# Query and key sum-of-squares in the gated-delta section: row-form matmuls, an SBUF staging tile and a transpose back, with new entries in the shared task schedule

A Trainium2 kernel in raw Bass, reviewed for correctness before it was run.

## The reference

~~~python
import math
import jax
import jax.numpy as jnp
from jax import lax
import numpy as np
D_MODEL = 1024
BATCH = 1
SEQ = 512
DEPTH = 1
FOX_HEADS = 4
FOX_HEAD_DIM = D_MODEL // 16
RET_HEADS = 4
RET_HEAD_DIM = D_MODEL // 16
GDN_HEADS = 4
GDN_HEAD_DIM = D_MODEL // 8
FOX_WIDTH = FOX_HEADS * FOX_HEAD_DIM
RET_WIDTH = RET_HEADS * RET_HEAD_DIM
GDN_WIDTH = GDN_HEADS * GDN_HEAD_DIM
D_MIX = FOX_WIDTH + RET_WIDTH + GDN_WIDTH
Q_BLOCK = 128
RET_CHUNK = 128
GDN_CHUNK = 64
CONV_WIDTH = 4
RET_ANGLE_BASE = 10000.0
N_GROUPS = 4
EXPERTS_PER_GROUP = 8
TOP_K_EXPERTS = 2
EXPERT_FF = D_MODEL // 4
NORM_EPS = 1e-6
IN_SPLITS = (FOX_WIDTH, FOX_WIDTH, FOX_WIDTH, FOX_HEADS,
             RET_WIDTH, RET_WIDTH, RET_WIDTH, RET_WIDTH,
             GDN_WIDTH, GDN_WIDTH, GDN_WIDTH, GDN_WIDTH, GDN_HEADS, GDN_HEADS)
D_IN = sum(IN_SPLITS)
kernel_name = "hybrid_fox_retnet_gdn_hmoe"
F32 = jnp.float32
def rms_norm(x, w):
    xf = x.astype(F32)
    y = xf * lax.rsqrt(jnp.mean(xf * xf, axis=-1, keepdims=True) + NORM_EPS)
    return (y * w.astype(F32)).astype(x.dtype)
def head_rms(t):
    return t * lax.rsqrt(jnp.mean(t * t, axis=-1, keepdims=True) + NORM_EPS)
def l2_normalize(t):
    return t * lax.rsqrt(jnp.sum(t * t, axis=-1, keepdims=True) + NORM_EPS)
def split_columns(y):
    cuts = np.cumsum(IN_SPLITS)[:-1].tolist()
    return jnp.split(y, cuts, axis=-1)
def to_heads(t, n_heads):
    b, s, _ = t.shape
    return t.reshape(b, s, n_heads, -1).transpose(0, 2, 1, 3)
def merge_heads(t):
    b, h, s, d = t.shape
    return t.transpose(0, 2, 1, 3).reshape(b, s, h * d)
def rotary(t, pos):
    d = t.shape[-1]
    inv = 1.0 / (RET_ANGLE_BASE ** jnp.linspace(0.0, 1.0, d // 2, dtype=F32))
    ang = pos[:, None] * inv[None, :]
    cos, sin = jnp.cos(ang), jnp.sin(ang)
    t1, t2 = t[..., : d // 2], t[..., d // 2:]
    return jnp.concatenate([t1 * cos - t2 * sin, t1 * sin + t2 * cos], axis=-1)
def fox_attention(q, k, v, log_f):
    b, h, s, d = q.shape
    scale = d ** -0.5
    c = jnp.cumsum(log_f, axis=-1)
    nb = s // Q_BLOCK
    qb = q.reshape(b, h, nb, Q_BLOCK, d).transpose(2, 0, 1, 3, 4)
    cb = c.reshape(b, h, nb, Q_BLOCK).transpose(2, 0, 1, 3)
    kpos = jnp.arange(s)
    def one_block(args):
        q_blk, c_blk, i = args
        logits = jnp.einsum("bhqd,bhkd->bhqk", q_blk, k) * scale + c_blk[..., None] - c[..., None, :]
        qpos = i * Q_BLOCK + jnp.arange(Q_BLOCK)
        logits = jnp.where(kpos[None, :] <= qpos[:, None], logits, -jnp.inf)
        p = jax.nn.softmax(logits, axis=-1)
        return jnp.einsum("bhqk,bhkd->bhqd", p, v)
    o = lax.map(one_block, (qb, cb, jnp.arange(nb)))
    return o.transpose(1, 2, 0, 3, 4).reshape(b, h, s, d)
def retention(q, k, v):
    b, h, s, dk = q.shape
    dv = v.shape[-1]
    C = RET_CHUNK
    n = s // C
    log_g = jnp.log1p(-jnp.exp2(-5.0 - jnp.arange(h, dtype=F32)))
    idx = jnp.arange(C, dtype=F32)
    rel = idx[:, None] - idx[None, :]
    dmat = jnp.where(rel[None] >= 0, jnp.exp(jnp.maximum(rel, 0.0)[None] * log_g[:, None, None]), 0.0)
    qc = q.reshape(b, h, n, C, dk)
    kc = k.reshape(b, h, n, C, dk)
    vc = v.reshape(b, h, n, C, dv)
    scores = jnp.einsum("bhnid,bhnjd->bhnij", qc, kc) * dmat[None, :, None]
    o_intra = jnp.einsum("bhnij,bhnjv->bhniv", scores, vc)
    k_w = kc * jnp.exp((C - 1 - idx)[None, :] * log_g[:, None])[None, :, None, :, None]
    chunk_kv = jnp.einsum("bhncd,bhncv->nbhdv", k_w, vc)
    chunk_decay = jnp.exp(C * log_g)[None, :, None, None]
    def step(state, kv):
        return state * chunk_decay + kv, state
    _, s_prev = lax.scan(step, jnp.zeros((b, h, dk, dv), F32), chunk_kv)
    q_w = qc * jnp.exp((idx + 1.0)[None, :] * log_g[:, None])[None, :, None, :, None]
    o_inter = jnp.einsum("bhncd,nbhdv->bhncv", q_w, s_prev)
    return (o_intra + o_inter).reshape(b, h, s, dv)
def causal_depthwise_conv(x, w):
    kw, ch = w.shape
    return lax.conv_general_dilated(
        x, w[:, None, :].astype(x.dtype), window_strides=(1,), padding=[(kw - 1, 0)],
        dimension_numbers=("NWC", "WIO", "NWC"), feature_group_count=ch)
def gated_delta_rule(q, k, v, g, beta):
    b, h, s, dk = q.shape
    dv = v.shape[-1]
    C = GDN_CHUNK
    n = s // C
    qc = (q * dk ** -0.5).reshape(b, h, n, C, dk)
    kc = k.reshape(b, h, n, C, dk)
    vc = v.reshape(b, h, n, C, dv)
    gc = jnp.cumsum(g.reshape(b, h, n, C), axis=-1)
    bc = beta.reshape(b, h, n, C, 1)
    idx = jnp.arange(C)
    incl = idx[:, None] >= idx[None, :]
    strict = idx[:, None] > idx[None, :]
    diff = gc[..., :, None] - gc[..., None, :]
    decay = jnp.where(incl, jnp.exp(jnp.where(incl, diff, 0.0)), 0.0)
    kb = kc * bc
    lower = jnp.where(strict, jnp.einsum("bhnid,bhnjd->bhnij", kb, kc) * decay, 0.0)
    a_mat = lower + jnp.eye(C, dtype=F32)
    rhs = jnp.concatenate([vc * bc, kb * jnp.exp(gc)[..., None]], axis=-1)
    sol = lax.linalg.triangular_solve(a_mat, rhs, left_side=True, lower=True, unit_diagonal=True)
    u0, w = sol[..., :dv], sol[..., dv:]
    attn = jnp.where(incl, jnp.einsum("bhnid,bhnjd->bhnij", qc, kc) * decay, 0.0)
    g_last = gc[..., -1]
    q_g = qc * jnp.exp(gc)[..., None]
    k_tail = kc * jnp.exp(g_last[..., None] - gc)[..., None]
    xs = (jnp.moveaxis(u0, 2, 0), jnp.moveaxis(w, 2, 0), jnp.moveaxis(attn, 2, 0),
          jnp.moveaxis(q_g, 2, 0), jnp.moveaxis(k_tail, 2, 0), jnp.moveaxis(g_last, 2, 0))
    def step(state, inp):
        u0_i, w_i, attn_i, q_i, k_i, gl_i = inp
        u = u0_i - jnp.einsum("bhcd,bhdv->bhcv", w_i, state)
        o = jnp.einsum("bhcd,bhdv->bhcv", q_i, state) + jnp.einsum("bhij,bhjv->bhiv", attn_i, u)
        state = state * jnp.exp(gl_i)[..., None, None] + jnp.einsum("bhcd,bhcv->bhdv", k_i, u)
        return state, o
    _, o = lax.scan(step, jnp.zeros((b, h, dk, dv), F32), xs)
    return jnp.moveaxis(o, 0, 2).reshape(b, h, s, dv)
def hybrid_mixer(h, w_in, fox_forget_bias, gdn_conv_w, gdn_a_log, gdn_dt_bias, gdn_norm_w, w_out):
    b, s, _ = h.shape
    y = jnp.einsum("bsd,dn->bsn", h, w_in)
    fq, fk, fv, ff, rq, rk, rv, rg, gq, gk, gv, gz, ga, gb = split_columns(y)
    log_f = jax.nn.log_sigmoid(ff.astype(F32) + fox_forget_bias.astype(F32)).transpose(0, 2, 1)
    o_fox = fox_attention(to_heads(fq, FOX_HEADS).astype(F32), to_heads(fk, FOX_HEADS).astype(F32),
                          to_heads(fv, FOX_HEADS).astype(F32), log_f)
    o_fox = merge_heads(o_fox)
    pos = jnp.arange(s, dtype=F32)
    rq_h = rotary(to_heads(rq, RET_HEADS).astype(F32), pos)
    rk_h = rotary(to_heads(rk, RET_HEADS).astype(F32), pos) * RET_HEAD_DIM ** -0.5
    o_ret = retention(rq_h, rk_h, to_heads(rv, RET_HEADS).astype(F32))
    o_ret = merge_heads(head_rms(o_ret)) * jax.nn.silu(rg.astype(F32))
    qkv = jnp.concatenate([gq, gk, gv], axis=-1).astype(F32)
    qkv = jax.nn.silu(causal_depthwise_conv(qkv, gdn_conv_w.astype(F32)))
    cq, ck, cv = jnp.split(qkv, [GDN_WIDTH, 2 * GDN_WIDTH], axis=-1)
    log_a = -jnp.exp(gdn_a_log.astype(F32)) * jax.nn.softplus(ga.astype(F32) + gdn_dt_bias.astype(F32))
    beta = jax.nn.sigmoid(gb.astype(F32))
    o_gdn = gated_delta_rule(l2_normalize(to_heads(cq, GDN_HEADS)), l2_normalize(to_heads(ck, GDN_HEADS)),
                             to_heads(cv, GDN_HEADS), log_a.transpose(0, 2, 1), beta.transpose(0, 2, 1))
    o_gdn = merge_heads(head_rms(o_gdn) * gdn_norm_w.astype(F32)) * jax.nn.silu(gz.astype(F32))
    mix = jnp.concatenate([o_fox, o_ret, o_gdn], axis=-1).astype(h.dtype)
    return jnp.einsum("bsm,md->bsd", mix, w_out).astype(h.dtype)
def hier_moe(h, rg_w, rg_b, re_w, re_b, w1, w3, w2):
    b, s, d = h.shape
    t = h.reshape(b * s, d)
    n_exp = N_GROUPS * EXPERTS_PER_GROUP
    grp_prob = jax.nn.softmax(jnp.einsum("td,dg->tg", t, rg_w).astype(F32) + rg_b.astype(F32), axis=-1)
    grp_p, grp_idx = lax.top_k(grp_prob, 1)
    exp_logits = jnp.einsum("td,dn->tn", t, re_w).astype(F32).reshape(-1, N_GROUPS, EXPERTS_PER_GROUP)
    exp_logits = exp_logits + re_b.astype(F32)
    sel = jnp.take_along_axis(exp_logits, grp_idx[:, :, None], axis=1)[:, 0]
    exp_p, exp_idx = lax.top_k(jax.nn.softmax(sel, axis=-1), TOP_K_EXPERTS)
    gate_w = grp_p * exp_p / jnp.sum(exp_p, axis=-1, keepdims=True)
    flat = grp_idx * EXPERTS_PER_GROUP + exp_idx
    gates = jnp.einsum("tk,tkn->tn", gate_w, jax.nn.one_hot(flat, n_exp, dtype=F32))
    gates = gates.reshape(-1, N_GROUPS, EXPERTS_PER_GROUP)
    out = jnp.zeros((t.shape[0], d), F32)
    for gi in range(N_GROUPS):
        a = jnp.einsum("td,edf->tef", t, w1[gi]).astype(F32)
        u = jnp.einsum("td,edf->tef", t, w3[gi]).astype(F32)
        hid = jax.nn.silu(a) * u * gates[:, gi, :, None]
        out = out + jnp.einsum("tef,efd->td", hid, w2[gi].astype(F32))
    return out.reshape(b, s, d).astype(h.dtype)
def setup_inputs(seed: int = 0) -> dict:
    key = jax.random.key(seed)
    ks = jax.random.split(key, 20)
    def nrm(k, shape, scale):
        return scale * jax.random.normal(k, shape, F32)
    x = jax.random.normal(ks[0], (BATCH, SEQ, D_MODEL), F32)
    norm1_w = 1.0 + nrm(ks[1], (DEPTH, D_MODEL), 0.02)
    w_in = nrm(ks[2], (DEPTH, D_MODEL, D_IN), D_MODEL ** -0.5)
    fox_forget_bias = jnp.linspace(1.0, 5.0, FOX_HEADS, dtype=F32)[None, :] + nrm(ks[3], (DEPTH, FOX_HEADS), 0.1)
    gdn_conv_w = nrm(ks[4], (DEPTH, CONV_WIDTH, 3 * GDN_WIDTH), CONV_WIDTH ** -0.5)
    gdn_a_log = jnp.log(jax.random.uniform(ks[5], (DEPTH, GDN_HEADS), F32, 1.0, 16.0))
    dt = jnp.exp(jax.random.uniform(ks[6], (DEPTH, GDN_HEADS), F32, math.log(1e-3), math.log(0.1)))
    gdn_dt_bias = dt + jnp.log(-jnp.expm1(-dt))
    gdn_norm_w = 1.0 + nrm(ks[7], (DEPTH, GDN_HEAD_DIM), 0.02)
    w_out = nrm(ks[8], (DEPTH, D_MIX, D_MODEL), D_MIX ** -0.5)
    norm2_w = 1.0 + nrm(ks[9], (DEPTH, D_MODEL), 0.02)
    router_group_w = nrm(ks[10], (DEPTH, D_MODEL, N_GROUPS), D_MODEL ** -0.5)
    router_group_b = nrm(ks[11], (DEPTH, N_GROUPS), 0.01)
    router_expert_w = nrm(ks[12], (DEPTH, D_MODEL, N_GROUPS * EXPERTS_PER_GROUP), D_MODEL ** -0.5)
    router_expert_b = nrm(ks[13], (DEPTH, N_GROUPS, EXPERTS_PER_GROUP), 0.01)
    expert_w1 = nrm(ks[14], (DEPTH, N_GROUPS, EXPERTS_PER_GROUP, D_MODEL, EXPERT_FF), D_MODEL ** -0.5)
    expert_w3 = nrm(ks[15], (DEPTH, N_GROUPS, EXPERTS_PER_GROUP, D_MODEL, EXPERT_FF), D_MODEL ** -0.5)
    expert_w2 = nrm(ks[16], (DEPTH, N_GROUPS, EXPERTS_PER_GROUP, EXPERT_FF, D_MODEL), EXPERT_FF ** -0.5)
    final_norm_w = 1.0 + nrm(ks[17], (D_MODEL,), 0.02)
    return {"x": x, "norm1_w": norm1_w, "w_in": w_in, "fox_forget_bias": fox_forget_bias,
            "gdn_conv_w": gdn_conv_w, "gdn_a_log": gdn_a_log, "gdn_dt_bias": gdn_dt_bias,
            "gdn_norm_w": gdn_norm_w, "w_out": w_out, "norm2_w": norm2_w,
            "router_group_w": router_group_w, "router_group_b": router_group_b,
            "router_expert_w": router_expert_w, "router_expert_b": router_expert_b,
            "expert_w1": expert_w1, "expert_w3": expert_w3, "expert_w2": expert_w2,
            "final_norm_w": final_norm_w}
def reference(x, norm1_w, w_in, fox_forget_bias, gdn_conv_w, gdn_a_log, gdn_dt_bias, gdn_norm_w,
              w_out, norm2_w, router_group_w, router_group_b, router_expert_w, router_expert_b,
              expert_w1, expert_w3, expert_w2, final_norm_w):
    for l in range(DEPTH):
        h = rms_norm(x, norm1_w[l])
        x = x + hybrid_mixer(h, w_in[l], fox_forget_bias[l], gdn_conv_w[l], gdn_a_log[l],
                             gdn_dt_bias[l], gdn_norm_w[l], w_out[l])
        h = rms_norm(x, norm2_w[l])
        x = x + hier_moe(h, router_group_w[l], router_group_b[l], router_expert_w[l], router_expert_b[l],
                         expert_w1[l], expert_w3[l], expert_w2[l])
    return rms_norm(x, final_norm_w)
_drawn_inputs = setup_inputs
def setup_inputs(seed=0):
    import zlib
    import numpy as np
    out = dict(_drawn_inputs(seed))
    spreads = {}
    factors = {'gdn_norm_w': 3.372,
     'router_group_b': 15.118,
     'router_expert_b': 13.492,
     'final_norm_w': 8.255,
     'norm2_w': 3.113}
    for name, (base, spread) in spreads.items():
        noise = np.random.default_rng([zlib.crc32(name.encode()), seed]).standard_normal(out[name].shape)
        drawn = base * np.exp(spread * noise) if base else spread * noise
        out[name] = jnp.asarray(drawn.astype(out[name].dtype))
    for name, factor in factors.items():
        out[name] = (out[name] * factor).astype(out[name].dtype)
    return out
~~~

## The kernel before

This version passed the check below.

Parts that the change does not touch are left out, as marked.

~~~python
from contextlib import ExitStack
import math
import numpy as np
import concourse.bass as bass
from concourse import mybir
F32 = mybir.dt.float32
F32R = mybir.dt.float32r
BF16 = mybir.dt.bfloat16
I32 = mybir.dt.int32
U32 = mybir.dt.uint32
ACT = mybir.ActivationFunctionType
ALU = mybir.AluOpType
AX_X = mybir.AxisListType.X
P = 128
D = 1024
S = 512
T = S // P
KC = D // P
HK = KC // 2
NH = 4
HD = 64
GW = NH * P
EPS = 1e-6
NG = 4
EG = 8
NE = NG * EG
FF = 256
CAP = 64
PAIRS = NE // 2
NEG = -1e30
LEVELS = 6
HB = P // 2
FQ, FK, FV, FFG = 0, 256, 512, 768
RQ, RK, RV, RG = 772, 1028, 1284, 1540
GQ, GK, GV, GZ, GA, GB = 1796, 2308, 2820, 3332, 3844, 3848
WMAX = 260
GROUPS = [("n", "zb", GZ + 260, 260), ("n", "fv", FV, 260),
          ("t", "v0", GV, 256), ("t", "v1", GV + 256, 256), ("t", "k0", GK, 256), ("t", "k1", GK + 256, 256),
          ("t", "q0", GQ, 256), ("t", "q1", GQ + 256, 256),
          ("n", "rq", RQ, 256), ("n", "rk", RK, 256), ("n", "rv", RV, 256), ("n", "za", GZ, 260), ("n", "rg", RG, 256),
          ("t", "fq", FQ, 256), ("t", "fk", FK, 256)]
GIDX = {g[1]: i for i, g in enumerate(GROUPS)}
NIN = len(GROUPS)
NOUT = 4
GR_IN = 2 * NIN
GR = GR_IN + 2 * NOUT
AFTER = {g: [] for g in range(GR_IN)}
for _i in range(NIN):
    AFTER[2 * _i + 1].append(("evac", _i))
AFTER[3].append(("gates",))
AFTER[5].append(("gcum",))
AFTER[6] += [("vt", 0), ("vt", 1)]
AFTER[7].append(("cB",))
AFTER[8] += [("vt", 2), ("vt", 3)]
AFTER[9].append(("sq", 0, 0))
AFTER[11].append(("sq", 0, 1))
AFTER[12].append(("ss", 0))
AFTER[13].append(("sq", 1, 0))
AFTER[15].append(("sq", 1, 1))
AFTER[16] += [("ss", 1), ("kt",)]
AFTER[17] += [("prep", 0), ("prep", 1)]
AFTER[18].append(("xt", 0))
for _i in range(LEVELS):
    AFTER[18 + _i].append(("lv", 0, _i))
AFTER[24] += [("fin", 0), ("prep", 2), ("prep", 3)]
AFTER[25].append(("xt", 1))
for _i in range(LEVELS - 1):
    AFTER[25 + _i].append(("lv", 1, _i))
AFTER[26].append(("silu",))
AFTER[29] += [("lv", 1, LEVELS - 1), ("fin", 1)]
FOX = [(u // T, u % T) for u in range(NH * T)]
KSTEPS = len(FOX) + 2
WS = {3 * n: n for n in range(1, T)}
OO = {3 * n + 1: n for n in range(T)}
RS = {2: (0, 0), 3: (0, 2), 8: (2, 0), 9: (2, 2)}
RO = {4: 0, 5: 1, 10: 2, 11: 3}
MT = [0, 1, 4, 5, 6, 7, 2, 3]
PW = [S - j * P for j in range(T)]
POFF = [sum(PW[:j]) for j in range(T)]
def tensor_orders():
    a, b = [("par",)] + [("xT", t, i) for t in range(T) for i in range(2)], []
    for g in range(GR_IN):
        if g % 2 == 0:
            kind = GROUPS[g // 2][0]
            a += [("y", g // 2, n) for n in range(T if kind == "n" else 2)]
        for task in AFTER[g]:
            if task[0] == "vt":
                b.append(task)
            elif task[0] == "gcum":
                b.append(task)
            elif task[0] == "cB":
                b += [("cB", h) for h in range(NH)]
            elif task[0] == "ss":
                b.append(task)
            elif task[0] == "kt":
                b += [("kt", h) for h in range(NH)]
            elif task[0] == "prep":
                b += [(n, task[1]) for n in ("gcB", "bB", "KK", "QK")]
            elif task[0] == "xt":
                b += [("XT", 2 * task[1]), ("XT", 2 * task[1] + 1)]
            elif task[0] == "lv":
                _, pr, lv = task
                b += [("Y", 2 * pr, lv), ("Y", 2 * pr + 1, lv)]
                if lv:
                    b += [("UT", 2 * pr, lv), ("UT", 2 * pr + 1, lv)]
                b += [("Xp" if lv < LEVELS - 1 else "Up", 2 * pr + i, lv) for i in range(2)]
            elif task[0] == "fin":
                for t in (2 * task[1], 2 * task[1] + 1):
                    b += [("wT", t), ("u0", t)]
    b += [("rT", i) for i in range(4)]
    for k in range(KSTEPS):
        if k < 16:
            a.append(("fS", k))
        if 1 <= k <= 16:
            a.append(("fT", k - 1))
        if k >= 2:
            a.append(("fO", k - 2))
        if k in WS:
            b.append(("wS", WS[k]))
        if k in OO:
            b.append(("o", OO[k]))
            if OO[k] < T - 1:
                b.append(("Sp", OO[k]))
        if k in RS:
            n, j0 = RS[k]
            b += [("rS", n + i, j) for j in (j0, j0 + 1) for i in range(2)]
        if k in RO:
            b.append(("rO", RO[k]))
    a += [("mT", c) for c in MT]
    for n in range(NOUT):
# ... lines 131 to 133 left out
ORDER_A, ORDER_B = tensor_orders()
BANK = {}
# ... lines 136 to 146 left out
CONST = {}
_at = 0
for _name, _n in [("ident", P), ("eps", 1), ("eps128", 1), ("ones", P), ("iota", CAP), ("tok1", T), ("thr", 8),
                  ("desc", NE), ("gdesc", NG), ("rankm", P), ("tri", P), ("strict", P), ("negmask", P), ("nM1", HB), ("id64", HB),
                  ("cos", T * 32), ("sin", T * 32), ("nM", (LEVELS - 1) * HB), ("dm", NH * S)]:
    CONST[_name] = (_at, _n)
    _at += _n
NCONST = _at
NSTAY = CONST["tri"][0]
def constant_table():
# ... lines 157 to 163 left out
    put("rankm", row < col)
    put("ident", row == col)
    put("strict", row < col)
    put("ones", np.ones((P, P)))
    bits = np.concatenate([np.where(col > row, NEG, 0.0), row == col], 1).astype(np.float32).view(np.uint32) >> 16
    put("negmask", bits.astype(np.uint16).view(np.float32))
# ... lines 170 to 173 left out
    for n in range(LEVELS - 1):
        b = 2 << n
        lv.append(-((row // (2 * b) == blk // (2 * b)) & (row % (2 * b) >= b) & (blk % (2 * b) < b)).astype(np.float32))
    put("nM", np.stack(lv, 1))
    dm = []
    for h in range(NH):
        rel = np.arange(S)[None, :] - row
        dm.append(np.where(rel >= 0, np.exp(np.maximum(rel, 0) * math.log1p(-(2.0 ** (-5 - h)))), 0.0) * HD ** -0.5)
    put("dm", np.stack(dm, 1))
    lin = (np.arange(HD // 2, dtype=np.float32) / np.float32(HD // 2 - 1)).astype(np.float32)
# ... lines 184 to 188 left out
    put("iota", np.tile(np.arange(CAP), (P, 1)))
    put("tok1", pos + 1)
    put("thr", np.tile(np.arange(8) * CAP, (P, 1)))
    put("desc", np.tile(NE - np.arange(NE), (P, 1)))
    put("gdesc", np.tile(NG - np.arange(NG), (P, 1)))
# ... lines 194 to 196 left out
def build(nc, consts, x, n1w, w_in, foxb, convw, alog, dtb, gnw, w_out, n2w, rgw, rgb, rew, reb,
          ew1, ew3, ew2, fnw, out):
    KB = 1024
    BASE = 16512
# ... lines 201 to 203 left out
    RM = R2 + 29 * KB
# ... lines 205 to 207 left out
    R5 = R9 + 20 * KB
    R4 = R5 + 8 * KB
    R3 = R4 + 20 * KB
    with ExitStack() as ctx:
        def at(name, shape, offset, dt=F32):
            return nc.alloc_sbuf_tensor_at(name, shape, dt, offset=BASE + offset)
        def sem(name):
            return ctx.enter_context(nc.semaphore(name))
        arena = ctx.enter_context(nc.sbuf_tensor("arena", [P, (229344 - BASE) // 4 - 16], F32))
        CT = at("CT", [P, NCONST], C0)
        def const(name, *dims):
            a, n = CONST[name]
            v = CT[:, a:a + n]
            return v if not dims else v.rearrange(dims[0], **dims[1])
        tri, ident, strict = const("tri"), const("ident"), const("strict")
        maskb = const("negmask").bitcast(BF16)
        ones, eps = const("ones"), const("eps")
        nM = const("nM", "p (l n) -> p l n", dict(l=LEVELS - 1))
        id64 = const("id64")
# ... lines 227 to 231 left out
        PDT = at("PDT", [P, 4], q0 + 32)
        PAL = at("PAL", [P, 4], q0 + 64)
        PFB = at("PFB", [P, 4], q0 + 96)
        PRB = at("PRB", [P, NG + NE], q0 + 128)
        PCW = at("PCW", [P, 4, 12], q0 + 288)
        PGN = at("PGN", [P, P], q0 + 480)
# ... lines 238 to 241 left out
        raw = [at(f"raw{i}", [P, HK, WMAX], R2 + i * gsz) for i in range(3)]
        whi = [at(f"whi{i}", [P, HK, WMAX], R2 + (3 + i) * gsz, F32R) for i in range(2)]
        wlo = [at(f"wlo{i}", [P, HK, WMAX], R2 + (5 + i) * gsz, F32R) for i in range(2)]
        assert 7 * gsz <= 29 * KB
        X0 = at("X0", [P, T, D], RM)
        mix = at("mix", [P, T, D], RM)
        rq = at("rq", [P, T, 256], R7)
        rk = at("rk", [P, T, 256], R7 + 4 * KB)
        rv = at("rv", [P, T, 256], R7 + 8 * KB)
        oret = at("oret", [P, T, 256], R7)
        osq = at("osq", [P, T, 256], R7 + 4 * KB)
        fqT = at("fqT", [P, 2, S], R8)
        fkT = at("fkT", [P, 2, S], R8 + 4 * KB)
        fv = at("fv", [P, T, 256], R8 + 8 * KB)
        cB8 = at("cB8", [P, NH, S], R9)
        n1b = at("n1b", [P, D], R9 + 12 * KB)
        PW48 = at("PW48", [4 * 12, P], R9)
        rqs = at("rqs", [P, 16], q0 - 64)
        junk = at("junk", [P, D], R9 + 8 * KB)
        cacc = [at(f"cacc{i}", [P, S], R9 + (8 + 2 * i) * KB) for i in range(2)]
        vS = [at(f"vS{i}", [P, S], R9 + (12 + 2 * i) * KB) for i in range(2)]
        nrm = [at(f"nrm{i}", [P, S], R4 + 2 * i * KB) for i in range(4)]
        rtmp = [at(f"rtmp{i}", [P, T, NH, 32], R9 + (8 + 2 * i) * KB) for i in range(4)]
        Sx = [at(f"Sx{i}", [P, S], R9 + (8 + 2 * i) * KB) for i in range(2)]
        Pf = [at(f"Pf{i}", [P, S], R9 + (12 + 2 * i) * KB) for i in range(2)]
        PT = [at(f"PT{i}", [P, T, P], R9 + (16 + 2 * i) * KB) for i in range(2)]
        small = at("small", [P, 1024], R9 + 16 * KB)
        attnT = at("attnT", [P, T, NH, P], R5)
        def pair(name, slot):
            return [at(f"{name}{i}", [P, NH, P], R4 + (slot * 2 + i) * 2 * KB) for i in range(2)]
        Nm, Xm, Um, Ym, Dm = (pair(n, i) for i, n in enumerate(("Nm", "Xm", "Um", "Ym", "Dm")))
        def compact(a, n):
            return a.rearrange("p h n -> p (h n)")[:, n * NH * HB:(n + 1) * NH * HB].rearrange("p (h n) -> p h n", h=NH)
        Xc, Uc, Yc = [compact(a, 0) for a in Xm], [compact(a, 1) for a in Xm], [compact(a, 0) for a in Ym]
        UP, DN = slice(0, HB), slice(HB, P)
        rqT = at("rqT", [P, 2, S], R4)
        rkT = at("rkT", [P, 2, S], R4 + 4 * KB)
        retP = [at("retP0", [P, sum(PW)], R4 + 8 * KB), at("retP1", [P, sum(PW)], R1)]
        St = at("St", [P, NH, P], R4 + 18 * KB)
        qT = at("qT", [P, NH, S], R3)
        kT = at("kT", [P, NH, S], R3 + 8 * KB)
        vb = at("vb", [P, T, NH, P], R3 + 16 * KB)
        kbg = at("kbg", [P, T, NH, P], R3 + 24 * KB)
# ... lines 285 to 295 left out
        GAB = sml(0, 32).rearrange("p (t n) -> p t n", t=T)
        FFT = sml(32, 16).rearrange("p (t n) -> p t n", t=T)
# ... lines 298 to 303 left out
        lf, lfc = sml(496, 16), sml(608, 16)
        ssk, ssq, rks, br, bgr, etr = (sml(512 + 16 * i, 16) for i in range(6))
        pb = [ctx.enter_context(nc.psum_tensor(f"bank{i}", [P, 512], F32)) for i in range(8)]
        full = [sem(f"full{i}") for i in range(8)]
# ... lines 308 to 341 left out
        CONVN = {"v0": 0, "v1": 2, "k0": 4, "k1": 6, "q0": 8, "q1": 10}
# ... lines 343 to 372 left out
        TG = at("TG", [P, T, PAIRS, 4], R3 + 38 * KB)
# ... lines 374 to 380 left out
        zt = at("zt", [P, D], R3 + 32 * KB)
        rv4 = lambda a, n, w: (rtA if n == 0 else rtB)[:, a:a + T * w].rearrange("p (t n) -> p t n", t=T)
        Wt, rank, oh1, oh2, LG = rv4(0, 0, NE), rv4(128, 0, NE), rv4(256, 0, NE), rv4(384, 0, NE), rv4(512, 0, NG + NE)
        r1 = lambda i: rtA[:, 656 + 4 * i:660 + 4 * i]
        gm, gmx, gsum, gp, m1, m2, mm1, e2, den, gate0, gate1, ss2, r2, ssf, rf = (r1(i) for i in range(15))
        ssp = rtA[:, 740:756]
# ... lines 387 to 393 left out
        h2d = nc.dram_tensor("h2d", [S, D], F32, kind="Internal")
        yd = nc.dram_tensor("yd", [2 * S, D], F32, kind="Internal")
# ... lines 396 to 414 left out
        LAST = [(0, 1), (2, 3), (4, 7), (5, 6)]
# ... lines 416 to 436 left out
        def _(sp):
# ... lines 438 to 513 left out
            with sp.Fori(0, n) as p:
                for u in range(PAIRS - 3):
                    U = p * PAIRS + u
# ... lines 517 to 544 left out
        def _(pe):
# ... lines 546 to 554 left out
            def granule(g):
# ... lines 556 to 560 left out
                for b in range(T if kind == "n" else 2):
# ... lines 562 to 566 left out
                    for c in range(HK):
# ... lines 568 to 578 left out
                        for i, (l, r) in enumerate(terms):
                            m = pe.matmul(o, l, r, start=(kc == 0 and i == 0), stop=(kc == KC - 1 and i == 2),
                                          skip_group_check=True)
                    if half == 1:
                        end(m, name)
                if half == 0:
                    m.then_inc(half_used, 1)
            def four(name, f):
                ps = begin(name)
                for h in range(NH):
# ... lines 589 to 591 left out
            def blocks(name, f, parts=(UP, DN)):
# ... lines 593 to 596 left out
                end(m, name)
            def mm(o, l, r):
                return pe.matmul(o, l, r, start=True, stop=True)
            def task(k):
                if k[0] == "vt":
                    h = k[1]
                    pe.wait_ge(silu_done, h + 1)
                    four(k, lambda t, o: pe.transpose(o, vS[h % 2][:, t * P:(t + 1) * P], ident))
                elif k[0] == "gcum":
                    pe.wait_ge(gates_done, 1)
                    ps = begin(k)
                    mm(ps[:, 0:16], tri, gg)
                    mm(ps[:, 16:32], ones, gg)
                    pe.matmul(ps[:, 32:48], tri, lf, start=True, stop=False)
                    end(pe.matmul(ps[:, 32:48], ones, lfc, start=False, stop=True), k)
                elif k[0] == "cB":
                    pe.wait_ge(cum_done, 2)
                    for h in range(NH):
                        four(("cB", h), lambda t, o: mm(o, c8[:, 4 * t + h:4 * t + h + 1].broadcast_to([P, P]), ident))
                elif k[0] == "ss":
                    ps = begin(k)
                    for h in range(NH):
                        pe.wait_ge(sq_done, NH * k[1] + h + 1)
                        for t in range(T):
                            m = mm(ps[:, 4 * t + h:4 * t + h + 1], nrm[h][:, t * P:(t + 1) * P], ones[:, 0:1])
                    end(m, k)
                elif k[0] == "kt":
                    for h in range(NH):
                        four(("kt", h), lambda t, o: pe.transpose(o, kT[:, h, t * P:(t + 1) * P], ident))
                elif k[0] == "prep":
                    t = k[1]
                    tk = slice(t * P, (t + 1) * P)
                    pe.wait_ge(rk_done, 1)
                    four(("gcB", t), lambda h, o: mm(o, cum[:, 4 * t + h:4 * t + h + 1].broadcast_to([P, P]), ident))
                    four(("bB", t), lambda h, o: mm(o, br[:, 4 * t + h:4 * t + h + 1].broadcast_to([P, P]), ident))
                    four(("KK", t), lambda h, o: mm(o, kT[:, h, tk], kT[:, h, tk]))
                    four(("QK", t), lambda h, o: mm(o, kT[:, h, tk], qT[:, h, tk]))
                elif k[0] == "xt":
                    for t in (2 * k[1], 2 * k[1] + 1):
                        pe.wait_ge(uinit, t + 1)
                        blocks(("XT", t), lambda h, r, o: mm(o, Uc[t % 2][r, h, :], id64[r, :]))
                elif k[0] == "lv":
                    _, pr, lv = k
                    for i in range(2):
                        t = 2 * pr + i
                        wait_read(pe, ("Xp", t, lv - 1) if lv else ("XT", t))
                        if lv < LEVELS - 1:
                            blocks(("Y", t, lv), lambda h, r, o: mm(o, Nm[i][r, h, r], Xc[i][r, h, :]))
                        else:
                            blocks(("Y", t, lv), lambda h, r, o: mm(o, Nm[i][UP, h, DN], Xc[i][UP, h, :]), (DN,))
                    if lv:
                        for i in range(2):
                            blocks(("UT", 2 * pr + i, lv), lambda h, r, o: mm(o, Xc[i][r, h, :], id64[r, :]))
                    for i in range(2):
                        t = 2 * pr + i
# ... lines 652 to 654 left out
                        if lv < LEVELS - 1:
                            blocks(("Xp", t, lv), lambda h, r, o: mm(o, Uc[i][r, h, :], Yc[i][r, h, :]))
                        else:
                            blocks(("Up", t, lv), lambda h, r, o: mm(o, Yc[i][DN, h, :], Um[i][DN, h, DN]), (UP,))
                elif k[0] == "fin":
                    for i in range(2):
                        t = 2 * k[1] + i
                        wait_read(pe, ("Up", t, LEVELS - 1))
                        pe.wait_ge(kt_done, NH)
                        four(("wT", t), lambda h, o: mm(o, kbg[:, t, h, :], Um[i][:, h, :]))
                        four(("u0", t), lambda h, o: mm(o, Um[i][:, h, :], vb[:, t, h, :]))
            pe.wait_ge(s_const, 16)
            pe.wait_ge(s_cw, 16)
            name = ("par",)
            end(pe.transpose(begin(name)[:, 0:48], PW48[:, :], ident[0:48, 0:48]), name)
            for t in range(T):
                pe.wait_ge(xn_done, t + 1)
                for i in range(2):
                    four(("xT", t, i), lambda c, o: pe.transpose(o, X0[:, t, (4 * i + c) * P:(4 * i + c + 1) * P], ident))
            for g in range(GR_IN):
                granule(g)
                for k in AFTER[g]:
                    task(k)
            for i in range(4):
                src = rq if i < 2 else rk
                pe.wait_ge(rot_done, 1 if i < 2 else 2)
                four(("rT", i), lambda t, o: pe.transpose(o, src[:, t, (i % 2) * P:(i % 2 + 1) * P], ident))
            pe.wait_ge(y_copied, 6)
            for k in range(KSTEPS):
# ... lines 684 to 691 left out
                if 1 <= k <= 16:
# ... lines 693 to 696 left out
                    for j in range(t + 1):
                        m = pe.transpose(ps[:, j * P:(j + 1) * P], Pf[(k - 1) % 2][:, j * P:(j + 1) * P], ident)
                    end(m, name)
                if k >= 2:
# ... lines 701 to 708 left out
                if k in WS:
                    n = WS[k]
                    wait_read(pe, ("Sp", n - 1))
                    four(("wS", n), lambda h, o: mm(o, kbg[:, n, h, :], St[:, h, :]))
                if k in OO:
                    n = OO[k]
# ... lines 715 to 724 left out
                    if n < T - 1:
                        four(("Sp", n), lambda h, o: mm(o, ktail[:, n, h, :], vb[:, n, h, :]))
                if k in RS:
                    n, j0 = RS[k]
                    for i in range(4):
                        wait_read(pe, ("rT", i))
                    for j in (j0, j0 + 1):
                        pair_banks = [begin(("rS", n + i, j)) for i in range(2)]
                        for i in range(2):
                            hp = slice(i * HD, (i + 1) * HD)
                            end(mm(pair_banks[i][:, 0:PW[j]], rkT[hp, n // 2, j * P:(j + 1) * P], rqT[hp, n // 2, j * P:S]),
                                ("rS", n + i, j))
                if k in RO:
# ... lines 738 to 748 left out
            for c in MT:
# ... lines 750 to 754 left out
                elif c >= 4:
                    pe.wait_ge(mixg_done, c - 3)
                four(("mT", c), lambda t, o: pe.transpose(o, mix[:, t, c * P:(c + 1) * P], ident))
            for c in MT[-4:]:
                wait_read(pe, ("mT", c))
            def turn_x2(n):
                for c in (2 * n, 2 * n + 1):
                    for t in range(T):
                        wait_read(pe, ("y", NIN + n, t))
                    four(("hT", c), lambda t, o: pe.transpose(o, x2[:, t, c * P:(c + 1) * P], ident))
            def logits(n):
                ps = begin(("lg",)) if n == 0 else psum(("lg",))
                if n == 0:
                    pe.wait_ge(rw_ready, 1)
                for c in (2 * n, 2 * n + 1):
                    b, used = BANK[("hT", c)]
                    pe.wait_ge(free[b], used + 1)
                    for t in range(T):
                        m = pe.matmul(ps[:, t * (NG + NE):(t + 1) * (NG + NE)], x2T[:, c, t * P:(t + 1) * P],
                                      rw[:, c, :], start=(c == 0 and t == 0), stop=(c == KC - 1),
                                      skip_group_check=True)
                if n == NOUT - 1:
# ... lines 777 to 814 left out
            def turn(U, s, use):
                pe.wait_ge(gathered[s], use * 16 + 16)
                pe.wait_ge(xt_ready, 2 * U + 2)
                for c in range(KC):
                    m = pe.transpose(pb[1 + c // 4][:, (c % 4) * P:(c % 4 + 1) * P], xg[s][:, c * P:(c + 1) * P], ident)
                m.then_inc(xt_full, 1)
            def start(p):
# ... lines 822 to 824 left out
            def unit(p, u):
# ... lines 826 to 837 left out
                if u == PAIRS - 1:
                    pe.wait_ge(idx_ready, U + 2)
                    for t in range(T):
                        m = pe.transpose(pb[0][:, t * P:(t + 1) * P], sel[:, t, :, :].rearrange("p a n -> p (a n)"), ident)
                    m.then_inc(selt_full, 1)
                pe.wait_ge(w3_full[s], third(p, u) * 16 + 16)
# ... lines 844 to 854 left out
                for c in range(2):
                    m = pe.transpose(pb[4][:, c * P:(c + 1) * P], hid[:, c, :], ident)
                m.then_inc(ht_full, 1)
                if u + 3 < PAIRS:
# ... lines 859 to 889 left out
        def _(act):
# ... lines 891 to 914 left out
            def evac(n):
                kind, what, _, w = GROUPS[n]
                if kind == "n":
                    for t in range(T):
                        name = ("y", n, t)
                        wait_full(act, name)
                        ps = psum(name)
                        cp = lambda dst, src: act.activation(dst, src, ACT.Copy)
                        if what == "fv":
                            cp(fv[:, t, :], ps[:, 0:256])
# ... lines 925 to 966 left out
                            weight_high(act, 2 * n + 4)
            def task(k):
                if k[0] == "evac":
                    evac(k[1])
                elif k[0] == "gates":
                    act.wait_ge(gexp_in, 1)
                    act.activation(e8, az, ACT.Exp, scale=-1.0)
                    act.activation(eb.rearrange("p (t n) -> p t n", t=T), GAB[:, :, 4:8], ACT.Exp, scale=-1.0)
                    act.activation(ea, PAL[:, :], ACT.Exp).then_inc(gexp_done, 1)
                elif k[0] == "gcum":
                    act.wait_ge(cum_done, 3)
                    act.activation(egc, cum[:, 0:16], ACT.Exp)
                    act.activation(egl, cum[:, 16:32], ACT.Exp)
                    act.activation(etl, tl, ACT.Exp).then_inc(cexp_done, 1)
                elif k[0] == "cB":
                    for h in range(NH):
                        name = ("cB", h)
                        wait_full(act, name)
                        release(act.activation(cB8[:, h, :], psum(name)[:, :], ACT.Copy), name)
                    act.wait_ge(free[BANK[name][0]], BANK[name][1] + 1)
                    act.sem_inc(cB_done, 1)
                elif k[0] == "ss" and k[1] == 1:
                    act.wait_ge(ss_read, 2)
                    act.activation(rks, ssk, ACT.Sqrt, bias=eps)
                    act.activation(rqs[:, :], ssq, ACT.Sqrt, scale=float(P), bias=const("eps128")).then_inc(root_done, 1)
                elif k[0] == "prep":
                    t = k[1]
                    i = t % 2
                    act.wait_ge(d_raw, t + 1)
                    name = ("gcB", t)
                    if t >= 2:
                        wait_read(act, ("Up", t - 2, LEVELS - 1))
                    j = act.activation(Xm[i][:, :, :], psum(name)[:, :].rearrange("p (h n) -> p h n", h=NH), ACT.Exp)
                    release(j, name)
                    act.activation(Dm[i][:, :, :], Dm[i][:, :, :], ACT.Exp).then_inc(d_exp, 1)
                elif k[0] == "xt":
                    for t in (2 * k[1], 2 * k[1] + 1):
                        name = ("XT", t)
                        wait_full(act, name)
                        release(act.activation(Xc[t % 2], vb4(name), ACT.Copy), name)
                elif k[0] == "silu":
                    act.wait_ge(z_in, 3)
                    act.activation(mix[:, :, 256:D], mix[:, :, 256:D], ACT.Silu).then_inc(silu2_done, 1)
                    act.activation(PDT[0:1, 0:1], eps[0:1, :], ACT.Exp)
                elif k[0] == "lv" and k[2]:
                    for i in range(2):
                        name = ("UT", 2 * k[1] + i, k[2])
# ... lines 1014 to 1026 left out
            for g in range(GR_IN):
                plain = g % 2 and GROUPS[g // 2][1] not in CONVN
                if not plain and (g % 2 or g < 2 or GROUPS[g // 2 - 1][1] not in CONVN):
                    weight_high(act, g + 2)
                for k in AFTER[g]:
                    task(k)
                    if plain and k[0] == "evac":
                        weight_high(act, g + 2)
            for i in range(4):
# ... lines 1036 to 1088 left out
            for j in range(2 * NOUT):
                if j + 2 < 2 * NOUT:
                    weight_high(act, GR_IN + j + 2)
                if j and j % 2 == 0:
                    squares_and_columns(j // 2 - 1)
            squares_and_columns(NOUT - 1)
# ... lines 1095 to 1107 left out
            def unit(p, u):
# ... lines 1109 to 1116 left out
                if u + 1 < PAIRS:
                    turned(U + 1)
            passes(act, unit, lambda p: turned(p * PAIRS))
            act.activation(PDT[0:1, 0:1], eps[0:1, :], ACT.Sqrt)
            for t in range(T):
# ... lines 1122 to 1126 left out
        def _(pool):
# ... lines 1128 to 1140 left out
            weight_low(1)
            def task(k):
                if k[0] == "prep":
                    t = k[1]
# ... lines 1145 to 1169 left out
            for g in range(GR_IN):
                weight_low(g + 2)
                for k in AFTER[g]:
                    task(k)
            pool.wait_ge(silu2_done, 1)
            for t in range(T):
# ... lines 1176 to 1226 left out
        def _(dve):
# ... lines 1228 to 1272 left out
            def gates():
# ... lines 1274 to 1294 left out
                dve.reciprocal(beta, eb)
                t3 = lambda a: a.rearrange("p (t n) -> p t n", t=T)
                link(dve.tensor_tensor(t3(gg), sp8[:, :, 0:4], ea.unsqueeze(1).broadcast_to([P, T, 4]), ALU.mult))
                dve.tensor_scalar(t3(lf), sp8[:, :, 4:8], -1.0, None, ALU.mult)
# ... lines 1299 to 1303 left out
            def task(k):
                if k[0] == "evac":
                    evac(k[1])
                elif k[0] == "sq":
                    for h in (2 * k[2], 2 * k[2] + 1):
                        dve.wait_ge(silu_done, NH * (k[1] + 1) + h + 1)
                        src = (kT if k[1] == 0 else qT)[:, h, :]
                        dve.tensor_tensor(nrm[h][:, :], src, src, ALU.mult).then_inc(sq_done, 1)
                elif k[0] == "gates":
                    gates()
                elif k[0] == "gcum":
                    wait_full(dve, k)
                    dve.tensor_copy(cum, psum(k)[:, 0:48]).then_inc(cum_done, 1)
                    dve.wait_ge(cum_done, 1)
                    dve.tensor_scalar(c8, cum[:, 32:48], -float(HD ** 0.5), None, ALU.mult).then_inc(cum_done, 1)
                    release(dve.tensor_tensor(tl, cum[:, 16:32], cum[:, 0:16], ALU.subtract), k)
                    dve.wait_ge(free[BANK[k][0]], BANK[k][1] + 1)
                    dve.sem_inc(cum_done, 1)
                    dve.wait_ge(cexp_done, 1)
                    link(dve.tensor_tensor(bgc, beta, egc, ALU.mult))
                elif k[0] == "vt":
                    h = k[1]
                    wait_full(dve, k)
                    dve.wait_ge(gates_done, 1)
                    bv = beta.rearrange("p (t n) -> p t n", t=T)[:, :, h:h + 1].broadcast_to([P, T, P])
                    release(dve.tensor_tensor(vb[:, :, h, :], v4(k), bv, ALU.mult), k)
                    dve.wait_ge(free[BANK[k][0]], BANK[k][1] + 1)
                    dve.sem_inc(vb_done, 1)
                elif k[0] == "ss":
                    wait_full(dve, k)
                    release(dve.tensor_copy(ssk if k[1] == 0 else ssq, psum(k)[:, 0:16]), k)
                    dve.wait_ge(free[BANK[k][0]], BANK[k][1] + 1)
                    dve.sem_inc(ss_read, 1)
                    if k[1]:
                        dve.wait_ge(root_done, 1)
                        link(dve.reciprocal(rks, rks))
                        dve.reciprocal(rqs[:, :], rqs[:, :])
                        dve.tensor_tensor(br, beta, rks, ALU.mult)
                        dve.tensor_tensor(bgr, bgc, rks, ALU.mult)
                        link(dve.tensor_tensor(etr, etl, rks, ALU.mult))
                        dve.sem_inc(rk_done, 1)
                elif k[0] == "kt":
                    dve.wait_ge(s_zero, 16 * 2 * T)
                    for h in range(NH):
                        name = ("kt", h)
                        wait_full(dve, name)
                        f = lambda a: a.rearrange("p (t n) -> p t n", t=T)[:, :, h:h + 1].broadcast_to([P, T, P])
                        dve.tensor_tensor(kbg[:, :, h, :], v4(name), f(bgr), ALU.mult)
                        release(dve.tensor_tensor(ktail[:, :, h, :], v4(name), f(etr), ALU.mult), name)
                        dve.wait_ge(free[BANK[name][0]], BANK[name][1] + 1)
                        dve.sem_inc(kt_done, 1)
                elif k[0] == "prep":
# ... lines 1356 to 1383 left out
                    dve.wait_ge(qg_ready, t + 1)
                    half = lambda m, r: m[r, :].unsqueeze(1).broadcast_to([HB, NH, HB])
                    dve.tensor_tensor(Yc[i][UP, :, :], Nm[i][UP, :, UP], half(const("nM1"), UP), ALU.mult)
                    link(dve.tensor_tensor(Yc[i][DN, :, :], Nm[i][DN, :, DN], half(const("nM1"), DN), ALU.mult))
# ... lines 1388 to 1406 left out
            for g in range(GR_IN):
                for k in AFTER[g]:
                    task(k)
            for k in range(KSTEPS):
                if k < 16:
# ... lines 1412 to 1426 left out
                if k in WS:
# ... lines 1428 to 1431 left out
                    release(dve.tensor_tensor(vb[:, n, :, :], v4(name), vb[:, n, :, :], ALU.add), name)
                if k in OO and OO[k] < T - 1:
                    n = OO[k]
                    name = ("Sp", n)
# ... lines 1436 to 1445 left out
                if k in RS:
                    n0, j0 = RS[k]
                    for jj in (j0, j0 + 1):
                        for n in (n0, n0 + 1):
                            name = ("rS", n, jj)
                            wait_full(dve, name)
                            if n >= 2 and jj == 0:
                                wait_full(dve, ("rO", n - 2))
                            release(dve.tensor_tensor(retP[n % 2][:, POFF[jj]:POFF[jj] + PW[jj]], psum(name)[:, 0:PW[jj]],
# ... lines 1455 to 1491 left out
            dve.tensor_copy(rankb[:, :], const("rankm"))
            dve.tensor_copy(onesb[:, :], ones)
            dve.wait_ge(s_x2, 16 * T)
            for n in range(NOUT):
# ... lines 1496 to 1516 left out
            def top(src, desc, mx_, one, scratch, n):
                b = lambda a: a.unsqueeze(2).broadcast_to([P, T, n])
                link(dve.tensor_reduce(mx_, src, AX_X, ALU.max))
                link(dve.tensor_tensor(scratch, src, b(mx_), ALU.is_equal))
# ... lines 1521 to 1591 left out
            def unit(p, u):
# ... lines 1593 to 1595 left out
                dve.wait_ge(ht_full, U + 1)
                v = lambda a: a.rearrange("q (p c) -> q p c", c=2)
                dve.scalar_tensor_tensor(out=hid[:, :, :].rearrange("q c p -> q p c"), in0=v(pb[7][:, 0:FF]),
                                         scalar=slot[:, u, 1:2], in1=v(sa[:, :]), op0=ALU.mult,
# ... lines 1600 to 1616 left out
            def start(p):
                for k in range(3):
                    one_hots(p * PAIRS + k, k)
                    if isinstance(p, int) and k == 0:
                        choice_weights()
                    entries(p * PAIRS + k, k, k, p * PAIRS)
                    if isinstance(p, int) and k == 0:
                        gate_columns()
                        dve.wait_ge(gw_full, 1)
# ... lines 1626 to 1652 left out
_INS = ["x", "norm1_w", "w_in", "fox_forget_bias", "gdn_conv_w", "gdn_a_log", "gdn_dt_bias", "gdn_norm_w", "w_out",
        "norm2_w", "router_group_w", "router_group_b", "router_expert_w", "router_expert_b",
        "expert_w1", "expert_w3", "expert_w2", "final_norm_w"]
_OUTS = [((1, S, D), "float32")]
def kernel(**inputs):
# ... lines 1658 to 1664 left out
    args = [nc.dram_tensor("const_dram", table.shape, _mybir.dt.from_np(table.dtype), kind="ExternalInput").ap()]
    for name in _INS:
# ... lines 1667 to 1671 left out
        args.append(nc.dram_tensor(f"in_{name}_dram", a.shape, _mybir.dt.from_np(a.dtype), kind="ExternalInput").ap())
    for i, (shape, dtype) in enumerate(_OUTS):
        dt = _mybir.dt.from_np(_np.dtype(dtype))
        args.append(nc.dram_tensor(f"out_{i}_dram", shape, dt, kind="ExternalOutput").ap())
# ... lines 1676 to 1679 left out
~~~

## The change

The sixteen one-column matmuls per norm group, each loading a fresh 128-column slice of `nrm[h]` as weights, become four matmuls with a 32-column block of ones as weights and `nrm[h]` streamed as a 512-wide operand. Each head's sums land in its own 32-partition strip of one bank. The bank is copied to `sst`, transposed back in a new `ssT` task, and one column per head and token tile is picked into `ssk` or `ssq`. On PE, the `kt` transposes are placed between `ss` 1 and `ssT` 1 to cover the staging copy.

~~~diff
--- before.py
+++ after.py
@@ -54,11 +54,11 @@
 AFTER[8] += [("vt", 2), ("vt", 3)]
 AFTER[9].append(("sq", 0, 0))
 AFTER[11].append(("sq", 0, 1))
 AFTER[12].append(("ss", 0))
-AFTER[13].append(("sq", 1, 0))
+AFTER[13] += [("ssT", 0), ("sq", 1, 0)]
 AFTER[15].append(("sq", 1, 1))
-AFTER[16] += [("ss", 1), ("kt",)]
+AFTER[16] += [("ss", 1), ("kt",), ("ssT", 1)]
 AFTER[17] += [("prep", 0), ("prep", 1)]
 AFTER[18].append(("xt", 0))
 for _i in range(LEVELS):
     AFTER[18 + _i].append(("lv", 0, _i))
@@ -89,9 +89,9 @@
             elif task[0] == "gcum":
                 b.append(task)
             elif task[0] == "cB":
                 b += [("cB", h) for h in range(NH)]
-            elif task[0] == "ss":
+            elif task[0] in ("ss", "ssT"):
                 b.append(task)
             elif task[0] == "kt":
                 b += [("kt", h) for h in range(NH)]
             elif task[0] == "prep":
@@ -259,8 +259,9 @@
         rqs = at("rqs", [P, 16], q0 - 64)
         junk = at("junk", [P, D], R9 + 8 * KB)
         cacc = [at(f"cacc{i}", [P, S], R9 + (8 + 2 * i) * KB) for i in range(2)]
         vS = [at(f"vS{i}", [P, S], R9 + (12 + 2 * i) * KB) for i in range(2)]
+        sst = at("sst", [P, S], R4 + 8 * KB)
         nrm = [at(f"nrm{i}", [P, S], R4 + 2 * i * KB) for i in range(4)]
         rtmp = [at(f"rtmp{i}", [P, T, NH, 32], R9 + (8 + 2 * i) * KB) for i in range(4)]
         Sx = [at(f"Sx{i}", [P, S], R9 + (8 + 2 * i) * KB) for i in range(2)]
         Pf = [at(f"Pf{i}", [P, S], R9 + (12 + 2 * i) * KB) for i in range(2)]
@@ -616,11 +617,13 @@
                 elif k[0] == "ss":
                     ps = begin(k)
                     for h in range(NH):
                         pe.wait_ge(sq_done, NH * k[1] + h + 1)
-                        for t in range(T):
-                            m = mm(ps[:, 4 * t + h:4 * t + h + 1], nrm[h][:, t * P:(t + 1) * P], ones[:, 0:1])
+                        m = mm(ps[32 * h:32 * h + 32, :], ones[:, 0:32], nrm[h][:, :])
                     end(m, k)
+                elif k[0] == "ssT":
+                    wait_read(pe, ("ss", k[1]))
+                    four(k, lambda t, o: pe.transpose(o, sst[:, t * P:(t + 1) * P], ident))
                 elif k[0] == "kt":
                     for h in range(NH):
                         four(("kt", h), lambda t, o: pe.transpose(o, kT[:, h, t * P:(t + 1) * P], ident))
                 elif k[0] == "prep":
@@ -984,9 +987,9 @@
                         wait_full(act, name)
                         release(act.activation(cB8[:, h, :], psum(name)[:, :], ACT.Copy), name)
                     act.wait_ge(free[BANK[name][0]], BANK[name][1] + 1)
                     act.sem_inc(cB_done, 1)
-                elif k[0] == "ss" and k[1] == 1:
+                elif k[0] == "ssT" and k[1] == 1:
                     act.wait_ge(ss_read, 2)
                     act.activation(rks, ssk, ACT.Sqrt, bias=eps)
                     act.activation(rqs[:, :], ssq, ACT.Sqrt, scale=float(P), bias=const("eps128")).then_inc(root_done, 1)
                 elif k[0] == "prep":
@@ -1330,9 +1333,15 @@
                     dve.wait_ge(free[BANK[k][0]], BANK[k][1] + 1)
                     dve.sem_inc(vb_done, 1)
                 elif k[0] == "ss":
                     wait_full(dve, k)
-                    release(dve.tensor_copy(ssk if k[1] == 0 else ssq, psum(k)[:, 0:16]), k)
+                    if k[1]:
+                        wait_read(dve, ("ssT", 0))
+                    release(dve.tensor_copy(sst[:, :], psum(k)[:, :]), k)
+                elif k[0] == "ssT":
+                    wait_full(dve, k)
+                    cols = psum(k)[:, :].rearrange("p (t h n) -> p t h n", h=NH, n=32)[:, :, :, 0]
+                    release(dve.tensor_copy((ssk if k[1] == 0 else ssq).rearrange("p (t h) -> p t h", t=T), cols), k)
                     dve.wait_ge(free[BANK[k][0]], BANK[k][1] + 1)
                     dve.sem_inc(ss_read, 1)
                     if k[1]:
                         dve.wait_ge(root_done, 1)
~~~

## The check

The check is the build for the chip, then a run in the instruction-level simulator with its race detector on. The run must end, and the outputs must be finite and agree with the reference within bounds. The ways it can end:

A. it passes
B. a data race: two accesses to the same memory (SBUF, PSUM or DRAM) that nothing orders, a PSUM bank conflict among them
C. a semaphore race: a wait that different increments can meet, or an increment or clear that is not ordered with a wait and can change what the wait sees
D. deadlock or hang: instructions wait on each other for ever, whether the build finds the cycle, the simulator stops, or the run times out
E. NaN or inf turns up in an output or on the way
F. wrong values: finite, but they differ from the reference by more than the check allows
G. a read of memory that was never written or still holds another tile's data, or an access out of bounds
H. the build refuses the kernel: no space, an operand or instruction that the hardware rules do not allow, or a check of the builder such as low-precision accumulation
I. the chip stops the program with an error

## The review, before the run

**Task order on DVE (least trusted).** PE, ACT, Pool and DVE walk the same list, now `AFTER[16] += [("ss", 1), ("kt",), ("ssT", 1)]`.

- Before, DVE's `ss` 1 branch waited on `root_done` and wrote `rks`, `rqs`, `br`, `bgr` and `etr`. The `kt` branch followed it.
- The diff puts the new `elif k[0] == "ssT":` above that tail. `dve.tensor_tensor(bgr, bgc, rks, ALU.mult)` and `link(dve.tensor_tensor(etr, etl, rks, ALU.mult))` therefore now run in `ssT` 1.
- DVE's loop is plain: `for g in range(GR_IN): for k in AFTER[g]: task(k)`. At g = 16 it copies `sst`, runs all four heads of `kt`, and only then runs `ssT` 1.
- `kt` computes `kbg` from `f(bgr)` and `ktail` from `f(etr)`. No wait there covers them: it has only `s_zero`, `wait_full` and the wait on its own release of the bank. A wait on `rk_done` would not help, because DVE itself raises it later.
- `bgr` and `etr` are `sml(576, 16)` and `sml(592, 16)`. The only visible writers are the two lines above, each run once. No earlier trip leaves old values, so the operands were never written and read as NaN in the simulator.
- All of `kbg` and `ktail` become NaN. They feed `("wT", t)`, `("wS", n)` and `("Sp", n)`, then the gated-delta output and the final result.

On PE the same order is harmless, because the `kt` transposes need only `kT`.

**Deadlock.** PE runs `ss` 1, `kt` 0–3, `ssT` 1. DVE can finish `kt` without `rk_done`. ACT has no `kt` task and waits for `ss_read` 2, which DVE raises in `ssT` 1 before it waits on `root_done`. PE's `prep` wait on `rk_done` comes after `ssT` 1. No cycle is visible.

**Bank order.** `tensor_orders` appends `ssT` exactly where PE issues it, so `begin` sees matching use counts. If `kt` reuses the bank of `ss` 1, `wait_read(pe, ("ss", 1))` is still a monotonic threshold.

**Semaphore counts.** `ss_read` rises once per `ssT`, two in total, against `wait_ge(ss_read, 2)`. `sq_done` thresholds are unchanged. `root_done` still rises once.

**`sst` reuse.** DVE writes it in `ss` 0. PE reads it after `wait_read(pe, ("ss", 0))`. DVE rewrites it in `ss` 1 after its own `wait_full` on `ssT` 0 and `wait_read(dve, ("ssT", 0))`. This is ordered.

**`sst` aliasing.** `R4 + 8 KB` lies just past `nrm[3]` and coincides with `Um[0]`. DVE's prep writes follow `wait_full` of `ssT` 1. The Pool prep body is not shown, but `weight_low(19)` appears to hold it behind PE's granule 17, which follows `ssT` 1. An early one-time zeroing of `Um[0]` would be damaged; that cannot be excluded from the text shown.

**`nrm` reuse.** `sq` 1 follows DVE's `wait_full` on `ss` 0, so PE has finished reading the first set.

**PSUM writes.** The output is `ps[32 * h:32 * h + 32, :]`: M = 32, N = 512, one bank, start partitions 0, 32, 64 and 96. The Trainium skill's PSUM page says a starting matmul clears flags per bank and 32-partition quadrant, so the four starts do not disturb each other. All 128 rows are written before the full copy. The skill's TensorE page allows these column tiles.

**Layout.** Transposed column `t*128 + 32*h + n` holds head h, tile t; taking n = 0 gives `[P, T, NH]`. That matches the `4 * t + h` order of `ssk`. Numerics are the same fp32 sum over 128 channels.

**Race view.** The early reads and later writes of `bgr` and `etr` are on one engine, with completed releases between them. The likely symptom is non-finite data rather than a reported race. A simulator that names the unwritten read would report G. Finite leftovers written through the same tensor would make it F.

A 3%, B 5%, C 1%, D 4%, E 60%, F 7%, G 17%, H 2%, I 1%.
Forecast: E.

## The result

The version read memory that it had not written, or went out of bounds.

~~~text
RuntimeError: Attempt to read data for sbuf tensor small_99 (id: 57) accessed memory that's uninitialized
~~~

## The repair

A later version passed the same check. Against the failing version:

~~~diff
--- before.py
+++ after.py
@@ -51,19 +51,19 @@
 AFTER[5].append(("gcum",))
 AFTER[6] += [("vt", 0), ("vt", 1)]
 AFTER[7].append(("cB",))
 AFTER[8] += [("vt", 2), ("vt", 3)]
 AFTER[9].append(("sq", 0, 0))
 AFTER[11].append(("sq", 0, 1))
 AFTER[12].append(("ss", 0))
 AFTER[13] += [("ssT", 0), ("sq", 1, 0)]
 AFTER[15].append(("sq", 1, 1))
-AFTER[16] += [("ss", 1), ("kt",), ("ssT", 1)]
+AFTER[16] += [("ss", 1), ("kt2",), ("ssT", 1), ("kt",)]
 AFTER[17] += [("prep", 0), ("prep", 1)]
 AFTER[18].append(("xt", 0))
 for _i in range(LEVELS):
     AFTER[18 + _i].append(("lv", 0, _i))
 AFTER[24] += [("fin", 0), ("prep", 2), ("prep", 3)]
 AFTER[25].append(("xt", 1))
 for _i in range(LEVELS - 1):
     AFTER[25 + _i].append(("lv", 1, _i))
 AFTER[26].append(("silu",))
@@ -86,20 +86,20 @@
         for task in AFTER[g]:
             if task[0] == "vt":
                 b.append(task)
             elif task[0] == "gcum":
                 b.append(task)
             elif task[0] == "cB":
                 b += [("cB", h) for h in range(NH)]
             elif task[0] in ("ss", "ssT"):
                 b.append(task)
-            elif task[0] == "kt":
-                b += [("kt", h) for h in range(NH)]
+            elif task[0] in ("kt", "kt2"):
+                b += [("kt", h) for h in ((0, 1) if task[0] == "kt2" else (2, 3))]
             elif task[0] == "prep":
                 b += [(n, task[1]) for n in ("gcB", "bB", "KK", "QK")]
             elif task[0] == "xt":
                 b += [("XT", 2 * task[1]), ("XT", 2 * task[1] + 1)]
             elif task[0] == "lv":
                 _, pr, lv = task
                 b += [("Y", 2 * pr, lv), ("Y", 2 * pr + 1, lv)]
                 if lv:
                     b += [("UT", 2 * pr, lv), ("UT", 2 * pr + 1, lv)]
@@ -254,19 +254,19 @@
         fkT = at("fkT", [P, 2, S], R8 + 4 * KB)
         fv = at("fv", [P, T, 256], R8 + 8 * KB)
         cB8 = at("cB8", [P, NH, S], R9)
         n1b = at("n1b", [P, D], R9 + 12 * KB)
         PW48 = at("PW48", [4 * 12, P], R9)
         rqs = at("rqs", [P, 16], q0 - 64)
         junk = at("junk", [P, D], R9 + 8 * KB)
         cacc = [at(f"cacc{i}", [P, S], R9 + (8 + 2 * i) * KB) for i in range(2)]
         vS = [at(f"vS{i}", [P, S], R9 + (12 + 2 * i) * KB) for i in range(2)]
-        sst = at("sst", [P, S], R4 + 8 * KB)
+        sst = at("sst", [P, S], R4 + 12 * KB)
         nrm = [at(f"nrm{i}", [P, S], R4 + 2 * i * KB) for i in range(4)]
         rtmp = [at(f"rtmp{i}", [P, T, NH, 32], R9 + (8 + 2 * i) * KB) for i in range(4)]
         Sx = [at(f"Sx{i}", [P, S], R9 + (8 + 2 * i) * KB) for i in range(2)]
         Pf = [at(f"Pf{i}", [P, S], R9 + (12 + 2 * i) * KB) for i in range(2)]
         PT = [at(f"PT{i}", [P, T, P], R9 + (16 + 2 * i) * KB) for i in range(2)]
         small = at("small", [P, 1024], R9 + 16 * KB)
         attnT = at("attnT", [P, T, NH, P], R5)
         def pair(name, slot):
             return [at(f"{name}{i}", [P, NH, P], R4 + (slot * 2 + i) * 2 * KB) for i in range(2)]
@@ -617,20 +617,20 @@
                 elif k[0] == "ss":
                     ps = begin(k)
                     for h in range(NH):
                         pe.wait_ge(sq_done, NH * k[1] + h + 1)
                         m = mm(ps[32 * h:32 * h + 32, :], ones[:, 0:32], nrm[h][:, :])
                     end(m, k)
                 elif k[0] == "ssT":
                     wait_read(pe, ("ss", k[1]))
                     four(k, lambda t, o: pe.transpose(o, sst[:, t * P:(t + 1) * P], ident))
-                elif k[0] == "kt":
-                    for h in range(NH):
+                elif k[0] in ("kt", "kt2"):
+                    for h in ((0, 1) if k[0] == "kt2" else (2, 3)):
                         four(("kt", h), lambda t, o: pe.transpose(o, kT[:, h, t * P:(t + 1) * P], ident))
                 elif k[0] == "prep":
                     t = k[1]
                     tk = slice(t * P, (t + 1) * P)
                     pe.wait_ge(rk_done, 1)
                     four(("gcB", t), lambda h, o: mm(o, cum[:, 4 * t + h:4 * t + h + 1].broadcast_to([P, P]), ident))
                     four(("bB", t), lambda h, o: mm(o, br[:, 4 * t + h:4 * t + h + 1].broadcast_to([P, P]), ident))
                     four(("KK", t), lambda h, o: mm(o, kT[:, h, tk], kT[:, h, tk]))
                     four(("QK", t), lambda h, o: mm(o, kT[:, h, tk], qT[:, h, tk]))
~~~

## Which parts matter

Each of these was run through the same check:

- only the part of the repair at lines 60 to 60 (from `AFTER[16] += [("ss", 1), ("kt",), ("ssT", 1)]`) of the failing version: read memory that it had not written, or went out of bounds ("RuntimeError: Attempt to read data for sbuf tensor Um0_105 (id: 63) accessed memory that's potentially conflicting with /   - sst_84 (line 213, ")
- only the part of the repair at lines 263 to 263 (from `sst = at("sst", [P, S], R4 + 8 * KB)`) of the failing version: read memory that it had not written, or went out of bounds, as before
- only the part of the repair at lines 626 to 627 (from `elif k[0] == "kt":`) of the failing version: was refused by the build ("AssertionError: ('kt', 2) /   line 680, in _: task(k) /   line 628, in task: four(("kt", h), lambda t, o: pe.transpose(o, kT[:, h, t * P:(t + 1) * P], ident))")
- the repair without its part at lines 95 to 96 (from `elif task[0] == "kt":`) of the failing version: was refused by the build ("AssertionError: ('kt', 0) /   line 680, in _: task(k) /   line 628, in task: four(("kt", h), lambda t, o: pe.transpose(o, kT[:, h, t * P:(t + 1) * P], ident))")
- the repair without its part at lines 263 to 263 (from `sst = at("sst", [P, S], R4 + 8 * KB)`) of the failing version: read memory that it had not written, or went out of bounds ("RuntimeError: Attempt to read data for sbuf tensor Um0_105 (id: 63) accessed memory that's potentially conflicting with /   - sst_84 (line 213, ")
- the repair without its part at lines 626 to 627 (from `elif k[0] == "kt":`) of the failing version: was refused by the build ("AssertionError: ('ssT', 1) /   line 680, in _: task(k) /   line 625, in task: four(k, lambda t, o: pe.transpose(o, sst[:, t * P:(t + 1) * P], ident))")

## Why

**The fault.** It lies in `AFTER[16] += [("ss", 1), ("kt",), ("ssT", 1)]` taken together with the place where the new DVE branch `elif k[0] == "ssT":` was cut in.

- Before the change, DVE's `ss` 1 branch ended in the tail that waits on `root_done` and writes `rks`, `rqs`, `br`, `bgr` and `etr`. The list then went on to `kt`.
- The change ends the `ss` branch after the copy into `sst`, so that tail now belongs to `ssT`. It also puts `kt` ahead of `ssT` 1.
- DVE follows the list with `for k in AFTER[g]:`. At g = 16 it copies the bank into `sst`, then enters `kt`, and only later would reach `ssT` 1.
- `kt` first does `dve.tensor_tensor(kbg[:, :, h, :], v4(name), f(bgr), ALU.mult)`. The only printed writer of `bgr` is in `ssT` 1, and the same holds for `etr`.
- The waits in `kt` are on `s_zero` and on the transposed bank. Neither covers `bgr`.

By `512 + 16 * i`, `bgr` is `sml(576, 16)` and `etr` is `sml(592, 16)`. The definition of `sml` is left out; a slice of `small` fits the message, "Attempt to read data for sbuf tensor small_99 (id: 57) accessed memory that's uninitialized". The message names no instruction. That the refused operand is `bgr`, the first one read, is read from the code.

**What the runs decide.** With only line 60 of the repair, no engine has a printed branch for `kt2`, so the effective order is `ss` 1, `ssT` 1, `kt`. The complaint about `small` goes away, so the order is the cause. For this read it is a real cure: the writes of `bgr` and `etr` now come before `kt` on the same engine, with a `link` call (its body is left out) on the last of them. With only the `sst` line moved, the kernel fails as before.

**A second fault stood behind it.** Line 60 alone then stops at `Um0_105`, "potentially conflicting with" `sst_84`. `Um` is slot 2, so `Um[0]` starts at R4 + (2·2 + 0)·2 KB = R4 + 8 KB, which is exactly where `sst` was put. The matmuls of `wT` and `u0` read all of `Um[i][:, h, :]`. The message means that some byte read from `Um[0]` still belonged to `sst`. A part of `Um[0]` filled earlier and not written again would explain it; those lines are left out.

The repair moves `sst` to R4 + 12 KB, which is `Ym[0]`. Its first half is `Yc[0]`, which DVE writes in `prep`. The repair without this line fails on `Um0`, so the line is needed.

**What is not part of the fault.** The split into `kt2` (heads 0 and 1) and `kt` (heads 2 and 3), at lines 95–96 and 626–627, keeps the transposes of two heads on PE ahead of `ssT` 1. The printed DVE branch still tests `"kt"` alone and still does all four heads after `ssT` 1. The two places must agree: leaving out either one is refused by the build, with `('kt', 0)` or `('ssT', 1)`. Those refusals show that PE's issue order must match `tensor_orders`, not that the split cures anything.

**Smallest repair the runs point to.** `AFTER[16] += [("ss", 1), ("ssT", 1), ("kt",)]` together with the `sst` move. That pair was not run on its own.

**Not settled.** Why exactly two heads go first is not shown; the assignment of banks is left out.

## On a chip

Read from the code, and not run on a chip: nothing would refuse the read, so the transposed keys would be multiplied by whatever the bytes of `bgr` and `etr` held to make `kbg` and `ktail`, and the gated-delta output would in general be wrong. The overlap of `sst` with `Um[0]` would likewise feed leftover sums of squares into `wT` and `u0` wherever those bytes are not rewritten; the lines that would show the extent are left out.

## The review in hindsight

The review named the cause exactly: the tail moved into `ssT` 1, DVE runs `kt` first, and `bgr` and `etr` have no earlier writer. The letter was wrong: it forecast E at 60% and gave G 17%.

The step that went wrong is "the operands were never written and read as NaN in the simulator". It followed the value to the output and took the NaN for the first symptom. The read in `kbg` comes before any NaN can reach a result, and a read of memory never written is a case of its own in the check's list. The review even wrote "A simulator that names the unwritten read would report G", but gave that the smaller chance.

On `sst` it computed that `R4 + 8 KB` "coincides with `Um[0]`" and said that damage to an early zeroing "cannot be excluded from the text shown". The later runs confirmed a second fault at that very overlap. The lines that could have settled it are left out, so leaving it open was fair.

## What to carry to other kernels

When a task in a shared schedule is split in two, list every value that its tail produced and check on each engine that the consumers still come after, and still wait for, the half that now holds the tail. An order that hides latency on one engine can put a read before its write on another that walks the same list. When a new staging tile is laid over a later buffer, work out the byte offset and check that every byte read from that buffer is written again after the staging use. If an SBUF operand of a VectorE instruction has no writer before its first read, expect the simulator to refuse that read, as here, ahead of any NaN downstream.
